# A change to a kernel

A Trainium2 kernel in Tile. Each change is traced through the code before it is run; then its result is given, and at the end why.

## The inputs

From the reference program:

~~~python
D_MODEL = 1024
BATCH = 1
SEQ = 256
DEPTH = 1
CHUNK = 64
EPS = 1e-6
RWKV_HEAD = 64
RWKV_HEADS = 8
RWKV_WIDTH = RWKV_HEADS * RWKV_HEAD
DECAY_LORA = 64
ICLR_LORA = 64
GATE_LORA = 128
GN_EPS = 64e-5
MLSTM_HEADS = 4
MLSTM_DK = 64
MLSTM_DV = 128
MLSTM_QK = MLSTM_HEADS * MLSTM_DK
MLSTM_WIDTH = MLSTM_HEADS * MLSTM_DV
CONV_WIDTH = 4
GATE_SOFTCAP = 15.0
MIX_WIDTH = RWKV_WIDTH + MLSTM_WIDTH
RWKV_COLS = 3 * RWKV_WIDTH + DECAY_LORA + ICLR_LORA + GATE_LORA
MLSTM_COLS = 2 * MLSTM_QK + 2 * MLSTM_WIDTH + 2 * MLSTM_HEADS
IN_COLS = RWKV_COLS + MLSTM_COLS
N_GROUPS = 4
EXPERTS_PER_GROUP = 8
N_EXPERTS = N_GROUPS * EXPERTS_PER_GROUP
TOP_K = 2
D_EXPERT = 256
DEPTH_2 = 2
N_EVEN = (DEPTH_2 + 1) // 2
N_ODD = DEPTH_2 // 2
GLA_HEADS = 4
GLA_DK = 64
GLA_DV = 128
GLA_RANK = 16
GLA_TAU = 16.0
GLA_CHUNK = 64
GLA_QK = GLA_HEADS * GLA_DK
GLA_V = GLA_HEADS * GLA_DV
SWA_HEADS = 8
SWA_KV_HEADS = 2
SWA_HEAD_DIM = 64
SWA_GROUP = SWA_HEADS // SWA_KV_HEADS
WINDOW = 128
def setup_inputs(seed=0):
    out = dict(first_inputs(seed))
    for name, value in second_inputs(seed + 1).items():
        if name != "x":
            out[name + "_2"] = value
    return out
def setup_inputs(seed=0):
    import zlib
    import numpy as np
    out = dict(_drawn_inputs(seed))
    spreads = {}
    factors = {'ada_b': 4.535,
     'mix_norm_w': 8.0,
     'rwkv_w_up': 25.304,
     'rwkv_k_k': 200.0,
     'rwkv_k_a': 4.478,
     'rwkv_gn_w': 64.0,
     'rwkv_gn_b': 200.0,
     'mlstm_conv_b': 200.0,
     'mlstm_i_b': 64.0,
     'mlstm_hn_w': 64.0,
     'ffn_norm_w': 34.528,
     'moe_b_group': 64.0,
     'moe_b_router': 64.0,
     'final_norm_w': 2.718,
     'gla_b_gate_2': 8.0,
     'gla_norm_w_2': 23.933,
     'attn_sinks_2': 200.0,
     'rwkv_w0': 8.0,
     'mlstm_conv_w': 8.0,
     'mlstm_f_b': 8.0,
     'ada_b_2': 2.956,
     'rel_bias_2': 20.594,
     'pool_scale_2': 5.947}
    for name, (base, spread) in spreads.items():
        noise = np.random.default_rng([zlib.crc32(name.encode()), seed]).standard_normal(out[name].shape)
        drawn = base * np.exp(spread * noise) if base else spread * noise
        out[name] = __import__('jax').numpy.asarray(drawn.astype(out[name].dtype))
    for name, factor in factors.items():
        out[name] = (out[name] * factor).astype(out[name].dtype)
    return out
~~~

## The kernel

This version passes the check below. Parts that the changes do not touch are left out, as marked.

~~~python
from contextlib import ExitStack
import numpy as np
import concourse.bass as bass
import concourse.tile as tile
from concourse import mybir
from concourse._compat import with_exitstack
F32 = mybir.dt.float32
F32R = mybir.dt.float32r
BF16 = mybir.dt.bfloat16
U32 = mybir.dt.uint32
I32 = mybir.dt.int32
AF = mybir.ActivationFunctionType
ALU = mybir.AluOpType
AX = mybir.AxisListType
PSUM = bass.MemoryType.PSUM
T = 256
D = 1024
EPS = 1e-6
GN_EPS = 64e-5
DECAY = float(np.exp(-0.5))
NEG = -1e30
LEVELS = (16, 32)
NWSLOT = 8
NSPLIT = 3
# ... lines 25 to 30 stand in the diff
    ("rwkv_k_a", 4), ("rwkv_r_k", 4), ("rwkv_gn_w", 4), ("rwkv_gn_b", 4), ("mlstm_conv_w", 16),
    ("mlstm_conv_b", 4), ("mlstm_hn_w", 4),
    ("norm_w_2", 32), ("gla_b_gate_2", 2), ("gla_norm_w_2", 1), ("pool_scale_2", 8),
]
VEC_OFF = {}
_o = 0
for _n, _r in VEC_ROWS:
    VEC_OFF[_n] = _o
    _o += _r
assert _o <= 128
def shape_constants():
    parts = []
    off = {}
    def put(name, a):
        a = np.asarray(a, np.float32)
        full = np.zeros((128, a.shape[1]), np.float32)
        full[: a.shape[0]] = a
        off[name] = (sum(p.shape[1] for p in parts), a.shape[1])
        parts.append(full)
    i = np.arange(128)
    j64 = np.arange(64)
    put("ident", np.eye(128))
    same = (i[:, None] // 64 == i[None, :] // 64).astype(np.float32)
    put("hsel", (i[:, None] // 64 == np.arange(2)[None, :]).astype(np.float32))
    put("late", np.zeros((128, 0)))
    put("bd", same)
    put("bdc", np.eye(128) - same / 64.0)
    s = (i % 64)[:, None]
    t = j64[None, :]
    strict = (t > s).astype(np.float32)
    incl = (t >= s).astype(np.float32)
    put("mask_si", np.concatenate([strict, incl], 1))
    put("eye64", (t == s).astype(np.float32))
    low = np.arange(16)[None, :] > np.arange(16)[:, None]
    put("neg_low16", np.broadcast_to(-low.astype(np.float32).reshape(1, 256), (128, 256)))
    for l in LEVELS:
        put(f"lev{l}", ((s // (2 * l) == t // (2 * l)) & (s // l < t // l)).astype(np.float32))
    rst = np.ones((128, T), np.float32)
    rst[:, ::64] = 0.0
    put("reset64", rst)
    put("negmask", np.where(i[:, None] <= np.arange(T)[None, :], 0.0, NEG))
    put("triu", (i[:, None] <= i[None, :]).astype(np.float32))
    put("striu", (i[:, None] < i[None, :]).astype(np.float32))
    put("iota32", np.broadcast_to(np.arange(32), (128, 32)))
    put("slots", np.broadcast_to(np.where(np.arange(32) < CAP, np.arange(32), -7), (128, 32)))
    put("gla_mask", incl)
    dist = np.arange(128)
    big = 16 + (np.log(np.maximum(dist, 1) / 16.0) / np.log(8.0) * 16).astype(np.int32)
    bucket = np.where(dist < 16, dist, np.minimum(big, 31))
    put("buckets", (np.arange(32)[:, None] == bucket[None, :]).astype(np.float32))
    put("ident_rev", np.eye(128)[::-1])
    put("pool", np.zeros((128, 0)))
    for w in (2, 4, 8, 16):
        t = np.arange(BAND)[None, :]
        d = t - i[:, None]
        win = ((d >= 0) & (d < w)).astype(np.float32)
        put(f"band{w}", win / np.float32(w) - (d == 0))
        t = t[:, :16]
        put(f"head{w}", win[:, :16] / np.minimum(t + 1, w).astype(np.float32) - (d[:, :16] == 0))
    return np.concatenate(parts, 1), off
CONST, COFF = shape_constants()
NEARLY, NCONST = COFF["late"][0], COFF["pool"][0]
class Net:
    def __init__(self, ctx, tc, I, const, out, dbg=None):
        self.tc, self.nc, self.I, self.out = tc, tc.nc, I, out
        self.dbg = dbg or {}
        self.cpool = ctx.enter_context(tc.tile_pool(name="const", bufs=1))
        self.wpool = ctx.enter_context(tc.tile_pool(name="wslots", bufs=NWSLOT))
        self.spool = ctx.enter_context(tc.tile_pool(name="wsplit", bufs=NSPLIT))
        self.tpool = ctx.enter_context(tc.tile_pool(name="work", bufs=NT4))
        self.mpool = ctx.enter_context(tc.tile_pool(name="misc", bufs=2))
        self.psum = ctx.enter_context(tc.tile_pool(name="psum", bufs=1, space=PSUM))
        self.dpool = ctx.enter_context(tc.tile_pool(name="scratch", bufs=1, space=bass.MemoryType.DRAM))
        self.const_ap = const
        self.lanes, self.done = [[], []], set()
# ... lines 106 to 116 left out
    def step(self, lane):
        name, gen = self.lanes[lane][0]
        if next(gen, None) is None:
            self.done.add(name)
            self.lanes[lane].pop(0)
# ... lines 122 to 124 left out
    def arrival(self):
        n = len(self.freed) - NWSLOT
        return max(self.loaded, self.freed[n] if n >= 0 else 0.0) + LOAD
    def fill(self, gap):
        end = self.now + gap
        while self.now < end:
# ... lines 131 to 137 left out
            else:
                break
        self.now = max(self.now, end)
    def need(self, *names):
        for n in names:
            lane = next((i for i in range(2) if any(m == n for m, _ in self.lanes[i])), None)
            while n not in self.done:
                self.step(lane)
    def hi(self, n=400):
        return self.tc.high_priority(offset=n)
    def dump(self, name, t, idx=None):
        if name in self.dbg:
            d = self.dbg[name]
            self.nc.gpsimd.dma_start(d if idx is None else d[idx], t)
# ... lines 152 to 154 left out
    def ps(self, name, tag="mm"):
        return self.psum.tile([128, 512], F32, name=name, tag=tag, bufs={"mm": 7, "ada": 1}[tag])
    def t4(self, name, dt=F32):
        return self.tpool.tile([128, 1024], dt, name=name, tag="t4")
# ... lines 159 to 163 left out
    def slot(self):
        self.loaded = self.arrival()
        self.freed.append(self.loaded)
        return self.wpool.tile([128, 2048], F32, name="w", tag="w")
# ... lines 168 to 171 left out
    def split(self, w, perm=None):
        nc = self.nc
        h = self.spool.tile([128, 1024], F32R, name="wh", tag="wh")
        l = self.spool.tile([128, 1024], F32R, name="wl", tag="wl")
        if perm is None:
            nc.scalar.copy(h, w)
            nc.vector.tensor_sub(l, w, h)
        else:
            (src, dst), n = perm, 1024 // 512
            for i in range(n):
                s = slice(i * 512, (i + 1) * 512)
                nc.scalar.copy(dst(h[:, s]), src(w[:, s]))
                nc.vector.tensor_sub(dst(l[:, s]), src(w[:, s]), dst(h[:, s]))
        return h, l
    def setup(self):
        nc, I = self.nc, self.I
# ... lines 188 to 218 left out
    def setup_rest(self):
        nc, I = self.nc, self.I
        cp = self.cpool
        small = lambda dst, src: self.small.append((dst, src))
# ... lines 223 to 235 left out
        for i, n in enumerate(("mlstm_i_b", "mlstm_f_b")):
# ... lines 237 to 242 left out
    def small_loads(self):
        for dst, src in self.small[:3]:
            self.nc.sync.dma_start(dst, src)
# ... lines 246 to 290 left out
    def ada_load(self, srcs, k):
        n = 2048 // len(srcs)
        w = self.slot()
        for i, ap in enumerate(srcs):
# ... lines 295 to 297 left out
    def ada_steps(self, which, srcs, rows, name, out):
# ... lines 299 to 309 left out
        self.ada_cols(acc, rows, name, out)
        yield 2.9
    def ada_cols(self, p, rows, name, out):
# ... lines 313 to 317 left out
        if rows:
# ... lines 319 to 321 left out
            for i, r0 in enumerate(rows):
# ... lines 323 to 335 left out
    def ada_vector(self, which, srcs, rows, name, out):
        nc = self.nc
        acc = None
        for k in range(8):
            w = self.ada_load(srcs, k)
            acc = w if acc is None else acc
# ... lines 342 to 353 left out
        self.ada_cols(p, rows, name, out)
    def ada_gate(self, m, half, name):
        g = self.t4(name)
        for i in range(2):
            p = self.ps("pgate")
            for j in range(4):
                o = 8 * half + 4 * i + j
                self.mm(p[:, j * 128:(j + 1) * 128], m[:, o:o + 1].to_broadcast([128, 128]), self.c("ident"),
                        start=True, stop=True)
            self.nc.scalar.copy(g[:, i * 512:(i + 1) * 512], p)
        return g
# ... lines 365 to 396 left out
    def modulate(self, banks, scale, shift, parts=True):
        nc = self.nc
        H = []
# ... lines 400 to 402 left out
        for b, p in enumerate(banks):
# ... lines 404 to 425 left out
    def cols(self, W, c0, n, perm=None, kcs=range(8)):
        self.jobs.append(self.col_pieces(W, c0, n, perm, kcs))
    def col_pieces(self, W, c0, n, perm, kcs):
        nc = self.nc
        per = 2048 // n
        v = W.rearrange("(k p) n -> p k n", p=128)
        for k0 in range(kcs.start, kcs.stop, per):
            w = self.slot()
# ... lines 434 to 440 left out
    def ahead(self, n=1):
        while len(self.pieces) < n and self.jobs:
            p = next(self.jobs[0], None)
            if p is None:
                self.jobs.pop(0)
            else:
                self.pieces.append(p)
    def piece(self):
        self.ahead(2)
        return self.pieces.pop(0)
# ... lines 451 to 453 left out
        for _ in range(n // 128):
# ... lines 455 to 469 left out
    def tok_steps(self, n, lhs, banks, start=True, stop=True):
        nc = self.nc
        for m in range(n // 2):
            for i, (kc, h, l) in enumerate(self.piece()):
# ... lines 474 to 483 left out
        for _ in gen:
# ... lines 485 to 503 left out
    def rwkv_prep(self, H, S):
# ... lines 505 to 515 left out
        for _ in range(4):
            next(kg)
        self.fill(0)
        def up(w, rhs, evac, name):
# ... lines 520 to 527 left out
        up(wa_up[0:64, :], th[0:64, :], lambda h, p: nc.scalar.activation(
            sw[:, h * T:(h + 1) * T], p, AF.Sigmoid, bias=self.vec("rwkv_w0", h)), "pw")
        av = self.t4("av")
        up(wa_up[64:128, :], lora[64:128, 0:T], lambda h, p: nc.scalar.activation(
# ... lines 532 to 575 left out
        self.need("r")
# ... lines 577 to 579 left out
        def gate():
            g = S["g"] = self.t4("g")
            up(g_up, sgd, lambda h, p: nc.scalar.copy(g[:, h * T:(h + 1) * T], p), "pg")
        S["gate"] = gate
# ... lines 584 to 597 left out
    def rwkv_core(self, S):
# ... lines 599 to 608 left out
        def pairs(cp, hh, o):
            src = (bt, kt)[o]
            p = self.ps("pab")
            for hp in range(4):
                for cc in range(2):
                    c = 2 * cp + cc
                    self.mm(p[P(cc), hp * 128:(hp + 1) * 128], ch(src, hp, c)[P(hh)],
# ... lines 616 to 631 left out
        def chores():
            def turned(src, dst):
                for cp in range(2):
                    p = self.ps("ptk")
                    for hp in range(4):
                        nc.tensor.transpose(p[:, hp * 128:(hp + 1) * 128], src(hp)[:, cp * 128:cp * 128 + 128], ident)
                    nc.scalar.copy(dst(cp), p.rearrange("p (u j) -> p u j", j=64))
                    yield
            def tok(n):
                t = t512[n] = self.t4("tk" + n).rearrange("p (cp u j) -> p cp u j", cp=2, j=64)
                src = S[n]
                yield from turned(lambda hp: src[:, hp * T:(hp + 1) * T], lambda cp: t[:, cp])
# ... lines 644 to 648 left out
            self.need("v")
# ... lines 650 to 677 left out
        for j in range(1, 15):
# ... lines 679 to 684 left out
            if j % 5 == 4:
                next(chore, None)
# ... lines 687 to 706 left out
        for cp in range(2):
# ... lines 708 to 713 left out
            next(chore, None)
# ... lines 715 to 721 left out
        for li, lev in enumerate(LEVELS):
            lm = self.c(f"lev{lev}")[:, None, :].to_broadcast([128, 8, 64])
            last = li == len(LEVELS) - 1
            for cp in range(2):
                p = product("pg", cp, aab, U)
                nc.vector.tensor_mul(u8(G, cp), p.rearrange("p (u s) -> p u s", s=64), lm)
                self.fill(0.5)
            next(chore, None)
            for cp in range(2):
                half = slice(cp * 512, (cp + 1) * 512)
                pu = product("pu", cp, Tm, G)
                pt = None if last else product("pt", cp, G, Tm)
                nc.vector.tensor_sub(U[:, half], U[:, half], pu)
                if not last:
                    nc.vector.tensor_sub(Tm[:, half], Tm[:, half], pt)
                next(chore, None)
                self.fill(0.5)
        for _ in chore:
            pass
        vt, bk, kk = t512["v"], t512["bt"], t512["kt"]
        W = []
        for cp in range(2):
# ... lines 744 to 752 left out
            w = self.t4("W")
            for half in range(2):
                p = self.ps("pw")
                for ui in range(4):
                    u = 4 * half + ui
# ... lines 758 to 761 left out
                nc.scalar.activation(w[:, half * 512:(half + 1) * 512], p, AF.Copy, scale=-1.0)
                self.fill(1.2)
            W.append(w.rearrange("p (u x j) -> p u x j", x=2, j=64))
# ... lines 765 to 768 left out
        for cc in range(2):
            cps = [cp for cp in range(2) if 2 * cp + cc in (1, 2)]
            p = self.ps("pm")
            for hp in range(4):
                for hh in range(2):
                    cp = cps[0]
                    u = 2 * hp + hh
                    self.mm(p[P(hh), hp * 64:(hp + 1) * 64], W[cp][P(cc), u, 0], bk[P(cc), cp, u],
# ... lines 777 to 782 left out
            for i, cp in enumerate(cl):
                for hp in range(4):
                    for hh in range(2):
# ... lines 786 to 789 left out
                        self.mm(o, bk[P(cc), cp, u], W[cp][P(cc), u, 1], start=False, stop=True,
                                         skip_group_check=True)
            for i, cp in enumerate(cl):
# ... lines 793 to 796 left out
            for i, cp in enumerate(cl):
                for hp in range(4):
                    for hh in range(2):
                        u = 2 * hp + hh
                        self.mm(p[P(hh), (i * 4 + hp) * 64:(i * 4 + hp + 1) * 64], W[cp][P(cc), u, 0],
                                         ABK[cp, hh][P(cc), 0, hp, 1], start=True, stop=True)
            for i, cp in enumerate(cl):
# ... lines 804 to 810 left out
            p = self.ps("py")
            for hp in range(4):
                for hh in range(2):
                    for cp in range(2):
                        u = 2 * hp + hh
                        o = p[P(hh), (hp * 2 + cp) * 64:(hp * 2 + cp + 1) * 64]
                        self.mm(o, W[cp][P(cc), u, 1], ABK[cp, hh][P(cc), 0, hp, 1],
# ... lines 818 to 826 left out
        for c in range(1, 4):
            zn = zt[:, c % 2]
            lam = S["lam"][:, :, c - 1:c].to_broadcast([128, 4, 64])
            if Z is None:
# ... lines 831 to 916 left out
    def mlstm_core(self, S):
# ... lines 918 to 932 left out
        u = m("gu", 4)
# ... lines 934 to 949 left out
        at = m("ga", 4)
# ... lines 951 to 1042 left out
    def add_gated(self, banks, c, ss=None):
# ... lines 1044 to 1046 left out
        for a in range(2):
            nc.vector.tensor_mul(t[:, a * 512:(a + 1) * 512], banks[a], self.gate[:, cols])
        for a in range(2):
            nc.vector.tensor_add(self.x[:, a, cols], self.x[:, a, cols], t[:, a * 512:(a + 1) * 512])
            if ss is not None:
                self.squares(ss, a, c, self.x[:, a, cols])
    def out_proj_half(self, W, H, half, banks, start, ss=None):
        for c in range(2):
            self.cols(W, c * 512, 512, kcs=range(4 * half, 4 * half + 4))
# ... lines 1056 to 1066 left out
        nc, I = self.nc, self.I
# ... lines 1068 to 1159 left out
        one_hot(0, 8)
        S["xg"] = self.gather(S, 0)
        one_hot(8, 24)
        nc.vector.reciprocal(wt[:, :, 0:1], wt[:, :, 0:1])
        nc.vector.tensor_mul(wt[:, :, 1:2], wt[:, :, 0:1], e1)
        nc.vector.tensor_mul(w8, w8, wt[:, :, :, None].to_broadcast([128, 2, 2, 8]))
        nc.vector.tensor_add(b8, w8[:, :, 0], w8[:, :, 1])
        cw = S["cw"] = small("cw", 2, 32)
        nc.vector.tensor_mul(cw.rearrange("p a (g e) -> p a g e", g=4), b8[:, :, None, :].to_broadcast([128, 2, 4, 8]), ohb)
        mx1 = S["mx"] = small("omx", 1)
        nc.vector.tensor_reduce(mx1, pos.rearrange("p a e -> p (a e)"), axis=AX.X, op=ALU.max)
        return S
    def gather(self, S, g):
        xg = [self.t4("xg") for _ in range(2)]
        cols = slice(g * 128, g * 128 + 256)
        for jp in range(4):
            p = self.ps("pxg")
            for i in range(2):
                j = 2 * jp + i
                n = 0
                for a in range(2):
                    for part in (S["xh"], S["xl"]):
                        self.mm(p[:, i * 256:(i + 1) * 256], part[a][:, j * 128:(j + 1) * 128], S["OH"][a][:, cols],
                                start=(i == 0 and n == 0), stop=(n == 3), skip_group_check=True)
                        n += 1
            for i in range(2):
                j = 2 * jp + i
                o = xg[j // 4][:, (j % 4) * 256:(j % 4 + 1) * 256]
                sc, sh = S["scale"][:, j:j + 1], S["shift"][:, j:j + 1]
                if i == 0:
                    self.nc.vector.tensor_scalar(o, p[:, 0:256], sc, sh, op0=ALU.mult, op1=ALU.add)
                else:
                    self.nc.scalar.activation(o, p[:, 256:512], AF.Identity, scale=sc, bias=sh)
        return xg
    def slot_weights(self, S):
        nc = self.nc
        ow = [self.t4("OHw") for _ in range(2)]
        for a in range(2):
            nc.gpsimd.tensor_tensor(ow[a].rearrange("p (e s) -> p e s", s=32),
                                    S["OH"][a].rearrange("p (e s) -> p e s", s=32),
                                    S["cw"][:, a, :, None].to_broadcast([128, 32, 32]), op=ALU.mult)
        yield
        OT = S["OT"] = [self.t4("OT", F32R) for _ in range(2)]
        for q in range(4):
            p = self.ps("pot")
            for i in range(2):
                g = 2 * q + i
                for a in range(2):
                    self.mm(p[:, i * T + a * 128:i * T + a * 128 + 128], S["OH"][a][:, g * 128:(g + 1) * 128],
                            self.ident_r, start=True, stop=True)
            nc.scalar.copy(OT[q // 2][:, (q % 2) * 512:(q % 2 + 1) * 512], p)
        cwp = self.ps("pcw")
        for g in range(8):
            for a in range(2):
                self.mm(cwp[:, g:g + 1], ow[a][:, g * 128:(g + 1) * 128], self.ones[:, 0:1],
                        start=(g == 0 and a == 0), stop=(a == 1), skip_group_check=True)
        cws = S["cws"] = self.mpool.tile([128, 8], F32, name="cws", tag="cws", bufs=1)
        nc.vector.tensor_copy(cws, cwp[:, 0:8])
        p = self.ps("pov")
        nc.tensor.transpose(p[0:1, 0:128], S["mx"], self.c("ident"))
        m1 = self.mpool.tile([1, 1], F32, name="om1", tag="om1", bufs=1)
        nc.vector.tensor_reduce(m1, p[0:1, 0:128], axis=AX.X, op=ALU.max)
        fi = S["flag"] = self.mpool.tile([1, 1], I32, name="ofl", tag="ofl", bufs=1)
        nc.vector.tensor_scalar(fi, m1, CAP - 0.5, None, op0=ALU.is_gt)
        yield
    def overflow(self, S, gate):
        nc, tc, I = self.nc, self.tc, self.I
        mp = self.mpool
        pos, cw = S["pos"], S["cw"]
        fl = nc.values_load(S["flag"][0:1, 0:1], engines=mybir.ALL_ENGINES, min_val=0, max_val=1)
        with tc.If(fl != 0):
            co = mp.tile([128, 2, 32], F32, name="cwo", tag="cwo", bufs=1)
            nc.vector.scalar_tensor_tensor(co, pos, CAP - 0.5, cw, op0=ALU.is_gt, op1=ALU.mult)
            cd = self.dpool.tile([32, 128, 2], F32, name="cwo_d")
            nc.gpsimd.dma_start(cd.rearrange("e p a -> p a e"), co, allow_slow_non_contiguous=True)
            yo = [self.t4("yov") for _ in range(2)]
            for a in range(2):
                nc.vector.memset(yo[a], 0.0)
            with tc.For_i(0, 32, 1) as e:
                part = lambda t: self.spool.tile([128, 1024], F32, name="wo", tag=t)
                wg, wu, wd = ([part("wh"), part("wl")] for _ in range(3))
                for w, n in ((wg, "moe_w_gate"), (wu, "moe_w_up")):
                    for i in range(2):
                        nc.gpsimd.dma_start(w[i].rearrange("p (o q) -> p o q", o=1),
                                            I[n][0, bass.ds(e, 1)].rearrange("o (p j) n -> p o (j n)", j=8)
                                            [:, :, i * 1024:(i + 1) * 1024])
                for i in range(2):
                    nc.gpsimd.dma_start(wd[i].rearrange("p (o n) -> p o n", o=1),
                                        I["moe_w_down"][0, bass.ds(e, 1)][:, i * 128:(i + 1) * 128]
                                        .rearrange("o p n -> p o n"))
                cc = mp.tile([128, 1, 2], F32, name="ccol", tag="occ", bufs=1)
                nc.gpsimd.dma_start(cc, cd[bass.ds(e, 1)].rearrange("o p a -> p o a"))
                for a in range(2):
                    pg = self.ps("pog")
                    for m, w in enumerate((wg, wu)):
                        for j in range(8):
                            o = (j % 4) * T + a * 128
                            self.mm(pg[:, m * 256:(m + 1) * 256], S["hT"][j // 4][:, o:o + 128],
                                             w[j // 4][:, (j % 4) * 256:(j % 4 + 1) * 256], start=(j == 0 and m == 0), stop=(j == 7),
                                             skip_group_check=True)
                    t = self.t4("ovt")
                    sg, act, aT = t[:, 0:256], t[:, 256:512], t[:, 512:768]
                    nc.scalar.activation(sg, pg[:, 0:256], AF.Sigmoid)
                    nc.vector.tensor_mul(act, sg, pg[:, 0:256])
                    nc.vector.tensor_mul(act, act, pg[:, 256:512])
                    nc.vector.tensor_scalar(act, act, cc[:, 0, a:a + 1], None, op0=ALU.mult)
                    pT = self.ps("poT")
                    for k in range(2):
                        nc.tensor.transpose(pT[:, k * 128:(k + 1) * 128], act[:, k * 128:(k + 1) * 128], self.c("ident"))
                    nc.scalar.copy(aT, pT[:, 0:256])
                    for c in range(2):
                        py = self.ps("poy")
                        for k in range(2):
                            self.mm(py, aT[:, k * 128:(k + 1) * 128],
                                             wd[k][:, c * 512:(c + 1) * 512],
                                             start=(k == 0), stop=(k == 1))
                        s = slice(c * 512, (c + 1) * 512)
                        nc.vector.tensor_add(yo[a][:, s], yo[a][:, s], py)
# ... lines 1278 to 1323 stand in the diff
            nc.vector.tensor_mul(t, sg, p[:, 0:256])
            nc.vector.tensor_mul(t, t, p[:, 256:512])
            return t
        def down(g, t):
            pT = self.ps("paT")
            for k in range(2):
                nc.tensor.transpose(pT[:, k * 128:(k + 1) * 128], t[:, k * 128:(k + 1) * 128], self.c("ident"))
            aT = self.t1("aT")
            nc.scalar.copy(aT, pT[:, 0:256])
            yh, yl = self.t4("mh", F32R), self.t4("ml", F32R)
            cwg = S["cws"][:, g:g + 1]
            for c in range(2):
                py = self.ps("pyd")
# ... lines 1337 to 1348 stand in the diff
                    o = S["OT"][g // 4][:, (g % 4) * T + a * 128:(g % 4) * T + a * 128 + 128]
                    self.mm(acc[a, c], o, yh[:, s], start=(g == 0), stop=False)
                    self.mm(acc[a, c], o, yl[:, s], start=False, stop=(g == 7))
                if g == 7:
# ... lines 1353 to 1359 stand in the diff
            gate_up(g, 0, p)
            if g == 0:
                next(weights)
            if g > 0:
                down(g - 1, prev)
            gate_up(g, 1, p)
            prev = act(p)
            if g == 0:
                next(weights)
            if g % 2 == 1 and g < 7:
                S["xg"] = self.gather(S, g + 1)
            next(chores, None)
            self.hook(g)
        down(7, prev)
    def final_norm(self, ss, w_row, out):
        for a in range(2):
            self.nc.vector.scalar_tensor_tensor(out(a), self.x[:, a], self.rstd(ss, a), w_row, op0=ALU.mult, op1=ALU.mult)
    def attn_consts(self):
        nc, I = self.nc, self.I
        cp = self.cpool
        self.sink = cp.tile([128, 8], F32, name="sink")
        nc.gpsimd.dma_start(self.sink, I["attn_sinks_2"].to_broadcast([128, 8]))
        self.wglr = cp.tile([128, 8, 16], F32, name="wglr")
        nc.gpsimd.dma_start(self.wglr, I["attn_w_in_2"][0].rearrange("(k p) n -> p k n", p=128)[:, :, 1536:1552])
        self.wgg = cp.tile([16, 256], F32, name="wgg")
        nc.gpsimd.dma_start(self.wgg, I["gla_w_gate_2"][0])
        self.gmask = cp.tile([128, 64], I32, name="gmask")
        nc.vector.tensor_copy(self.gmask, self.c("gla_mask"))
        rb = cp.tile([32, 8], F32, name="relb")
        nc.gpsimd.dma_start(rb, I["rel_bias_2"])
        yield
        p = self.ps("prb")
        self.mm(p[:, 0:8], self.c("buckets")[0:32, :], rb, start=True, stop=True)
        bv = cp.tile([128, 8], F32, name="bvec")
        nc.vector.tensor_copy(bv, p[:, 0:8])
        rows = self.t4("brow")
        nc.gpsimd.memset(rows[0:8, 0:384], NEG)
        p = self.ps("prr")
        self.mm(p[0:8, 0:128], bv, self.c("ident_rev"), start=True, stop=True)
        nc.vector.tensor_copy(rows[0:8, 128:256], p[0:8, 0:128])
        brow = self.dpool.tile([8, 384], F32, name="brow_d")
        nc.gpsimd.dma_start(brow, rows[0:8, 0:384])
        yield
        self.bias_d = self.dpool.tile([2, 128, 1024], F32, name="bias_d")
        for i in range(2):
            f = self.t4("bflip")
            src = bass.AP(tensor=brow.tensor, offset=brow.offset + 4 * i * 384, ap=[[1, 128], [384, 4], [1, 256]])
            nc.gpsimd.dma_start(f.rearrange("p (h k) -> p h k", h=4), src)
            yield
            t = self.t4("bias")
            for j in range(2):
                p = self.ps("pbf")
                self.mm(p, self.c("ident_rev"), f[:, j * 512:(j + 1) * 512], start=True, stop=True)
                nc.scalar.copy(t[:, j * 512:(j + 1) * 512], p)
            nc.gpsimd.dma_start(self.bias_d[i], t)
    def load_bias(self):
        t = [self.t4("bias") for _ in range(2)]
        for i in range(2):
            self.nc.gpsimd.dma_start(t[i], self.bias_d[i])
        return t
    def attn_in(self, H, S):
        nc, I = self.nc, self.I
        W = I["attn_w_in_2"][0]
        self.cols(W, 2064, 256)
        src = lambda t: t.rearrange("p (g i d) -> p i g d", g=2, i=4)
        dst = lambda t: t.rearrange("p (i g d) -> p i g d", g=2, i=4)
        self.cols(W, 1552, 512, (src, dst))
        for c0 in (0, 512, 1024):
            self.cols(W, c0, 512)
        self.ahead(1)
        p = self.ps("pgl")
        for kc in range(8):
            self.mm(p[0:16, 0:T], self.wglr[:, kc], H[kc // 4][0][:, (kc % 4) * T:(kc % 4 + 1) * T],
                             start=(kc == 0), stop=(kc == 7))
# ... lines 1434 to 1466 left out
        for _ in range(2):
# ... lines 1468 to 1496 left out
        def gate():
# ... lines 1498 to 1505 left out
        self.later("gg", gate())
    def gla(self, S):
# ... lines 1508 to 1511 left out
        at = self.t4("gat")
# ... lines 1513 to 1589 left out
        self.need("gg")
# ... lines 1591 to 1595 left out
    def swa(self, S, bias):
# ... lines 1597 to 1648 left out
        live = {}
        for n in range(len(order) + 3):
            if n < 8:
                live[n] = scores(*order[n])
            if 0 <= n - 3 < 8:
                values(*order[n - 3], live.pop(n - 3)[0])
# ... lines 1655 to 1660 left out
    def row_pieces(self, W, r0):
        nc = self.nc
        for half in range(2):
            w = self.slot()
            r = r0 + half * 256
            nc.sync.dma_start(w.rearrange("p (k n) -> p k n", k=2), W[r:r + 256, :].rearrange("(k p) n -> p k n", p=128))
            for k in range(2):
                h, l = self.split(w[:, k * 1024:(k + 1) * 1024])
                yield [(half * 2 + k, h, l)]
# ... lines 1670 to 1675 left out
    def mlp(self, H, ss, last):
# ... lines 1677 to 1679 left out
        for g in range(9):
# ... lines 1681 to 1696 left out
            if pend is not None:
                gp, ph, pl = pend
                def half(kc, h, l, c):
# ... lines 1700 to 1707 left out
                for _ in range(2 if gp == 7 else 4):
                    (kc, h, l), = self.piece()
                    for c in range(2):
                        half(kc, h, l, c)
            pend = cur
        ends = [self.piece()[0] for _ in range(2)]
        for c in range(2):
            for kc, h, l in ends:
                half(kc, h, l, c)
            self.add_gated([banks[0, c], banks[1, c]], c, ss)
        return r
    def pool_load(self):
        I = self.I
# ... lines 1721 to 1723 left out
        w = self.pool_w = self.slot()
# ... lines 1725 to 1757 left out
                h, l = (t[:, o:o + 256] for t in WS[c])
                for a in range(2):
                    ts = slice(o + a * 128, o + a * 128 + 128)
                    ob = banks[c][a][:, (gi % 2) * 256:(gi % 2 + 1) * 256]
                    self.mm(ob, hh[c][:, ts], h, start=(kc == 0 and gi % 2 == 0), stop=False, skip_group_check=True)
                    self.mm(ob, hh[c][:, ts], l, start=False, stop=False, skip_group_check=True)
                    self.mm(ob, hl[c][:, ts], h, start=False, stop=(kc == 1), skip_group_check=True)
            if gi % 2:
                self.add_gated(banks[c], c, ss)
        for gi in range(6):
            if gi < 4:
                pooled(gi)
            if gi > 1:
                product(gi - 2)
    def ada1(self, a, b, name, out, tokens=True):
        W = self.I["ada_w"][0]
        srcs = [W[:, 1024 * a:1024 * a + 1024], W[:, 1024 * b:1024 * b + 1024]] if b != a + 1 else \
            [W[:, 1024 * a:1024 * a + 2048]]
        self.later(name, self.ada_steps(0, srcs, [2 * a, 2 * b] if tokens else None, name, out), lane=1)
    def ada2(self, l, s, name, out):
        W = self.I["ada_w_2"][l, s]
        r = 12 + 6 * (2 * l + s)
        def steps():
            yield from (self.ada_vector if l else self.ada_steps)(1, [W[:, 0:2048]], [r, r + 2], name, out)
            out["sc"] = self.combine(out["m"], "norm_w_2", (2 * l + s) * 8, name + "s")
        self.later(name, steps(), lane=1)
    def ada2_gates(self, l, name, out):
        r = 12 + 12 * l + 4
        srcs = [self.I["ada_w_2"][l, s][:, 2048:3072] for s in range(2)]
        self.later(name, (self.ada_vector if l else self.ada_steps)(1, srcs, [r, r + 6], name, out), lane=1)
    def run(self):
        nc, I = self.nc, self.I
        A = {n: {} for n in ("m", "g1", "f", "00", "g20", "01", "10", "g21", "11")}
        self.setup()
        gen = self.ada_steps(0, [I["ada_w"][0][:, 0:2048]], [0, 2], "ada_m", A["m"])
        self.setup_rest()
        next(gen), next(gen)
        ss = self.ss()
        for a in range(2):
            for c in range(2):
                self.squares(ss, a, c, self.x[:, a, c * 512:(c + 1) * 512])
        xt = self.turn(self.normed(ss))
        self.all(gen)
        W = I["w_in"][0]
        for c0, n in ((1536, 256), (512, 512), (0, 512), (1024, 512), (1792, 512), (2304, 512), (2816, 512)):
            self.cols(W, c0, n)
        self.ahead(1)
        p = self.ps("pvec")
        nc.tensor.transpose(p[:, 0:8], self.mixw, self.c("ident")[0:8, 0:8])
        m = A["m"]["m"]
        sc = self.cpool.tile([128, 8], F32, name="sc_m")
        nc.vector.scalar_tensor_tensor(sc, m[:, 8:16], 1.0, p[:, 0:8], op0=ALU.add, op1=ALU.mult)
        H = self.modulate(xt, sc, m)
        self.setup_vectors()
        S, M = {}, {}
        self.later("mg", self.mlstm_gates(H, M))
        self.later("r", self.mixer_steps("r", 512, 0, H, S))
        self.later("v", self.mixer_steps("v", 512, 8, H, S))
        self.later("mqk", self.mlstm_qk(H, M))
        self.later("mv", self.mlstm_v(H, M))
        self.later("mo", self.mlstm_o(H, M))
        self.ada1(2, 5, "g1", A["g1"])
        self.ada1(3, 4, "f", A["f"], tokens=False)
        self.ada2(0, 0, "ada00", A["00"])
        self.ada2_gates(0, "gates20", A["g20"])
        self.ada2(0, 1, "ada01", A["01"])
        self.mark("H")
        self.rwkv_prep(H, S)
        self.mark("prep")
        Y = self.rwkv_core(S)
        self.mark("core")
        S["gate"]()
        yr = self.rwkv_out(S, Y)
        self.dump("yr", yr)
        self.mark("out")
# ... lines 1833 to 1851 stand in the diff
        mf = A["f"]["m"]
        scf = self.cpool.tile([128, 8], F32, name="sc_f")
        nc.vector.scalar_tensor_tensor(scf, mf[:, 8:16], 1.0, self.fnw, op0=ALU.add, op1=ALU.mult)
        R = self.route(ss, scf, mf)
        R["gate"] = A["g1"]["m"]
        ss = self.ss()
        late = {}
        def hook(g):
            if g == 4:
                late["fw"] = self.bcast_row(I["final_norm_w"].rearrange("(o d) -> o d", o=1), "fw")
            if g == 6:
                late["bias"] = self.load_bias()
        self.hook = hook
        self.moe(R, ss)
        self.dump("x2", self.x)
        y = [self.t4("y") for _ in range(2)]
        xn = [self.t4("xn") for _ in range(2)]
        sy = self.mpool.tile([128, 2], F32, name="sy", tag="sy", bufs=1)
        r1s = []
        for a in range(2):
            nc.vector.tensor_mul(y[a], self.x[:, a], late["fw"])
            junk = self.t4("junk")
            nc.scalar.activation(junk, y[a], AF.Square, accum_out=sy[:, a:a + 1])
            r1 = self.rstd(ss, a)
            r1s.append(r1)
            q = self.mpool.tile([128, 4], F32, name="q12", tag="q12", bufs=2)
            nc.vector.tensor_mul(q[:, 0:1], r1, r1)
            nc.vector.tensor_mul(q[:, 1:2], q[:, 0:1], sy[:, a:a + 1])
            self.first_half(q[:, 1:2])
            self.rsqrt(q[:, 2:3], q[:, 1:2])
            nc.vector.tensor_mul(q[:, 3:4], r1, q[:, 2:3])
            nc.vector.tensor_scalar(xn[a], y[a], q[:, 3:4], None, op0=ALU.mult)
        self.need("ada00")
        H = self.modulate(self.turn(xn), A["00"]["sc"], A["00"]["m"])
        for a in range(2):
            nc.scalar.activation(self.x[:, a], y[a], AF.Copy, scale=r1s[a])
        self.dump("x3", self.x)
        S = {}
        self.attn_in(H, S)
        osw = self.swa(S, late["bias"])
        self.dump("os", osw)
        self.need("gqk", "gv", "gates20")
        self.gate = self.ada_gate(A["g20"]["m"], 0, "g00")
        HH = [None, self.split_act(osw)]
        banks = {}
        self.later("po", self.out_proj_half(I["attn_w_out_2"][0], HH, 1, banks, True))
        og = self.gla(S)
        self.dump("og", og)
        self.need("po")
        HH[0] = self.split_act(og)
        ss = self.ss()
        self.all(self.out_proj_half(I["attn_w_out_2"][0], HH, 0, banks, False, ss))
        self.dump("x4", self.x)
        self.mlp_announce(I["mlp_w1_2"][0], I["mlp_w2_2"][0])
        self.ahead(1)
        self.need("ada01")
        self.gate = self.ada_gate(A["g20"]["m"], 1, "g01")
        H = self.norm_T(ss, A["01"]["sc"], A["01"]["m"])
        ss = self.ss()
        self.ada2(1, 0, "ada10", A["10"])
        self.ada2_gates(1, "gates21", A["g21"])
        self.ada2(1, 1, "ada11", A["11"])
        def last():
            self.need("ada10", "gates21")
            self.pool_load()
            g = self.ada_gate(A["g21"]["m"], 0, "g10")
            self.nc.gpsimd.tensor_tensor(g, g, self.pool_scale, op=ALU.mult)
            return g
        gate = self.mlp(H, ss, last)
        self.dump("x5", self.x)
        self.gate = gate
        xn = self.normed(ss)
        ss = self.ss()
        self.pool_mixer(xn, A["10"]["sc"], ss)
        self.dump("x6", self.x)
        self.mlp_announce(I["mlp_w1_2"][1], I["mlp_w2_2"][1])
        self.ahead(1)
        self.need("ada11")
        self.gate = self.ada_gate(A["g21"]["m"], 1, "g11")
        H = self.norm_T(ss, A["11"]["sc"], A["11"]["m"])
# ... lines 1932 to 1943 left out
_INS = ['x', 'c', 'ada_w', 'ada_b', 'mix_norm_w', 'w_in', 'rwkv_mu', 'rwkv_w0', 'rwkv_w_up', 'rwkv_a0', 'rwkv_a_up',
        'rwkv_g_up', 'rwkv_k_k', 'rwkv_k_a', 'rwkv_r_k', 'rwkv_gn_w', 'rwkv_gn_b', 'mlstm_conv_w', 'mlstm_conv_b',
        'mlstm_i_b', 'mlstm_f_b', 'mlstm_hn_w', 'w_out', 'ffn_norm_w', 'moe_w_group', 'moe_b_group', 'moe_w_router',
        'moe_b_router', 'moe_w_gate', 'moe_w_up', 'moe_w_down', 'final_norm_w', 'c_2', 'norm_w_2', 'ada_w_2',
# ... lines 1948 to 1950 left out
def kernel(**inputs):
# ... lines 1952 to 1955 left out
    for name in _INS:
        a = np.ascontiguousarray(inputs[name])
        arrays[f"in_{name}_dram"] = a
        args[name] = nc.dram_tensor(f"in_{name}_dram", a.shape, mybir.dt.from_np(a.dtype), kind="ExternalInput").ap()
    arrays["in_const_dram"] = CONST
    const = nc.dram_tensor("in_const_dram", CONST.shape, F32, kind="ExternalInput").ap()
    out = nc.dram_tensor("out_0_dram", _OUTS[0][0], F32, kind="ExternalOutput").ap()
# ... lines 1963 to 1966 left out
~~~

## The check

Each version is built for the chip and then run in the instruction-level simulator with its race detector on. The run must end, and the outputs must be finite and agree with the reference within bounds. A version can fail by a data race, a semaphore race, a deadlock, NaN or inf, wrong values, a read of memory that it has not written, or a refusal by the build. The simulator fills memory that was never written with NaN and refuses most reads of bytes that still belong to an earlier tile. Tile gives a tile its slot at its first write; tiles of one tag take their slots in the order in which the code first writes them, while other ready work may be reordered; a deadlock over slots is found when the kernel is built.

## Change 1, to the kernel above

~~~diff
--- before.py
+++ after.py
@@ -25,6 +25,7 @@
 LOAD = 2.91
 NT4 = 22
 CAP = 32
+MOE_AHEAD = 5
 BAND = 143
 VEC_ROWS = [
     ("rwkv_mu", 14), ("rwkv_w0", 4), ("rwkv_a0", 4), ("rwkv_k_k", 4),
@@ -1278,46 +1279,67 @@
             for a in range(2):
                 nc.vector.tensor_mul(yo[a], yo[a], gate)
                 nc.vector.tensor_add(self.x[:, a], self.x[:, a], yo[a])
-    def moe_loads(self):
-        I = self.I
-        Wg, Wu, Wd = I["moe_w_gate"][0], I["moe_w_up"][0], I["moe_w_down"][0]
-        w = self.moe_w = {}
-        def rows(W, key):
-            w[key] = self.slot()
-            self.nc.sync.dma_start(w[key], W.rearrange("(p j) n -> p (j n)", j=8))
-        def down(e):
-            w["d", e] = self.slot()
-            self.nc.sync.dma_start(w["d", e].rearrange("p (k n) -> p k n", k=2), Wd[e].rearrange("(k p) n -> p k n", p=128))
+    def moe_order(self):
         for g in range(9):
             for ep in range(2):
                 if g < 8:
                     for e in (4 * g + 2 * ep, 4 * g + 2 * ep + 1):
-                        rows(Wg[e], ("g", e))
-                        yield
-                        rows(Wu[e], ("u", e))
-                        yield
+                        yield "gate", e
+                        yield "up", e
                 if g > 0 and ep == 0:
                     for e in range(4 * g - 4, 4 * g):
-                        down(e)
-                        yield
+                        yield "down", e
+    def moe_loads(self):
+        nc, I = self.nc, self.I
+        self.moe_w, self.moe_free = {}, NWSLOT
+        for n, (kind, e) in enumerate(self.moe_order()):
+            spare = 0 <= n - NWSLOT < MOE_AHEAD
+            while not spare and self.moe_free == 0:
+                yield
+            W = I["moe_w_" + kind][0, e]
+            src = W.rearrange("(k p) n -> p k n", p=128) if kind == "down" else \
+                W.rearrange("(h p j) n -> p h (j n)", h=1, j=8)
+            if spare:
+                if n - NWSLOT < NSPLIT:
+                    w = [self.spool.tile([128, 1024], F32, name="we", tag=t) for t in ("wh", "wl")]
+                else:
+                    w = [self.t4("we") for _ in range(2)]
+                for h in range(2):
+                    v = src[:, h] if kind == "down" else src[:, 0, h * 1024:(h + 1) * 1024]
+                    nc.sync.dma_start(w[h], v)
+            else:
+                w = self.slot()
+                self.moe_free -= 1
+                if kind == "down":
+                    nc.sync.dma_start(w.rearrange("p (k n) -> p k n", k=2), src)
+                else:
+                    nc.sync.dma_start(w, src[:, 0])
+                w = [w[:, 0:1024], w[:, 1024:2048]]
+            self.moe_w[kind, e] = (w, spare)
+            yield
+    def moe_use(self, kind, e, half):
+        w, spare = self.moe_w[kind, e]
+        return w[half]
+    def moe_done(self, *keys):
+        for k in keys:
+            self.moe_free += not self.moe_w.pop(k)[1]
+        while self.moe_free > 0:
+            if next(self.expert_loads, self) is self:
+                break
     def moe(self, S, ss):
         nc = self.nc
-        w = self.moe_w
         acc = {(a, c): self.ps("pacc") for a in range(2) for c in range(2)}
         chores = self.attn_consts()
         weights = self.slot_weights(S)
-        def more(n):
-            for _ in range(n):
-                next(self.expert_loads, None)
         def gate_up(g, ep, p):
             for j in range(8):
                 for m in range(2):
                     for e in (2 * ep, 2 * ep + 1):
                         lo = (j % 4) * 256 + (g % 2) * 128 + 32 * e
                         self.mm(p[32 * e:32 * e + 32, m * 256:(m + 1) * 256], S["xg"][j // 4][:, lo:lo + 32],
-                                w["gu"[m], 4 * g + e][:, j * 256:(j + 1) * 256],
+                                self.moe_use(("gate", "up")[m], 4 * g + e, j // 4)[:, (j % 4) * 256:(j % 4 + 1) * 256],
                                 start=(j == 0 and m == 0), stop=(j == 7), skip_group_check=True)
-            more(4)
+            self.moe_done(*((k, 4 * g + 2 * ep + i) for i in range(2) for k in ("gate", "up")))
         def act(p):
             sg, t = self.t1("sgm"), self.t1("actm")
             nc.scalar.activation(sg, p[:, 0:256], AF.Sigmoid)
@@ -1337,12 +1359,12 @@
                 for k in range(2):
                     for e in range(4):
                         self.mm(py[32 * e:32 * e + 32, :], aT[:, k * 128 + 32 * e:k * 128 + 32 * e + 32],
-                                w["d", 4 * g + e][:, k * 1024 + c * 512:k * 1024 + (c + 1) * 512],
+                                self.moe_use("down", 4 * g + e, k)[:, c * 512:(c + 1) * 512],
                                 start=(k == 0), stop=(k == 1))
                 s = slice(c * 512, (c + 1) * 512)
                 nc.scalar.activation(yh[:, s], py, AF.Copy, scale=cwg)
                 nc.vector.scalar_tensor_tensor(yl[:, s], py, cwg, yh[:, s], op0=ALU.mult, op1=ALU.subtract)
-            more(4)
+            self.moe_done(*(("down", 4 * g + e) for e in range(4)))
             for c in range(2):
                 s = slice(c * 512, (c + 1) * 512)
                 for a in range(2):
@@ -1353,7 +1375,7 @@
                     self.add_gated([acc[a, c] for a in range(2)], c, ss)
         prev = None
         for g in range(8):
-            if g == 1:
+            if g == 2:
                 self.gate = self.ada_gate(S["gate"], 1, "g_f")
                 self.overflow(S, self.gate)
             p = self.ps("pgu")
@@ -1833,19 +1855,19 @@
         HH, banks = [self.split_act(yr), None], {}
         self.need("mg", "mqk", "mv", "mo")
         core, po = self.mlstm_core(M), self.out_proj_half(I["w_out"][0], HH, 0, banks, True)
+        self.need("g1")
+        self.gate = self.ada_gate(A["g1"]["m"], 0, "g_m")
         for _ in core:
             next(po, None)
-        self.need("g1")
-        self.gate = self.ada_gate(A["g1"]["m"], 0, "g_m")
         self.all(po)
         self.dump("ym", M["out"])
         HH[1] = M["parts"]
         ss = self.ss()
         self.expert_loads = self.moe_loads()
-        for _ in range(3):
+        for _ in range(NWSLOT - 4):
             next(self.expert_loads)
         self.all(self.out_proj_half(I["w_out"][0], HH, 1, banks, False, ss))
-        for _ in range(4):
+        for _ in range(4 + MOE_AHEAD):
             next(self.expert_loads)
         self.dump("x1", self.x)
         self.need("f")
~~~

### Trace

1. The diff, hunk by hunk.
- `MOE_AHEAD = 5` is new.
- `moe_order` yields the keys. `moe_loads` now puts loads n = 8..12 into spare tiles: `spool` tags "wh"/"wl" for 8..10, and "t4" pairs for 11 and 12. All other loads go to `slot()`, tag "w", counted by `moe_free`.
- `moe_use` and `moe_done` replace direct indexing and `more(4)`.
- `gate_up` and `down` read half tiles of 1024 columns.
- `overflow` and the gate `g_f` move from g == 1 to g == 2.
- In `run`, `need("g1")` and the gate `g_m` move ahead of the mlstm core. Preloads become 4 before the second half of the projection and 9 after it.

2. Load order by hand. Group 0 gives n = 0..7: gate0, up0, gate1, up1, gate2, up2, gate3, up3. Group 1 gives 8..11 = gate4, up4, gate5, up5; 12..15 = down0..3; 16..19 = gate6, up6, gate7, up7. Group 2 gives 20..23 = gate8, up8, gate9, up9; 24..27 = down4..7; 28..31 = gate10 through up11. The spares are therefore gate4, up4, gate5 (spool) and up5, down0 (t4).

3. Does the generator stall or run short? Four nexts issue n = 0..3 and take `moe_free` from 8 to 4. Nine more issue n = 4..7 (count 0) and n = 8..12, for which `spare` skips the wait. The pre-yield in `while not spare and self.moe_free == 0` is not entered during these.
- `gate_up(0,0)` frees 4, so n = 13..16 load.
- `gate_up(0,1)` frees 4, so 17..20 load.
- `gate_up(1,0)` reads 8..11, all loaded; `not True` adds 0.
- `down(0)` reads 12..15, loaded; it frees 3, so 21..23 load.
- `gate_up(1,1)` reads 16..19 and frees 4, so 24..27 load.
- `gate_up(2,0)` reads 20..23, then 28..31 load. `down(1)` reads 24..27, then 32..35 load. `gate_up(2,1)` reads 28..31.
From here eight tiles stay in rotation. At the end, `next(self.expert_loads, self) is self` breaks the loop. Every key exists before `moe_use` looks it up.

4. Layout. Gate W is [1024, 256]; `"(h p j) n -> p h (j n)"` with h=1, j=8 gives [128, 1, 2048], and `src[:, 0]` is the old `(p j)` view. Half h holds j = 4h..4h+3, and the read is `j // 4` with `(j % 4) * 256`, the same element as the old `j * 256`. Down W [256, 1024] becomes [128, 2, 1024]; half k with `c * 512` equals the old `k * 1024 + c * 512`. The views match, and dtype stays F32 in every tile. `part` in `overflow` already draws F32 tiles of [128, 1024] from these tags, so slot size does not grow.

5. Does `overflow` deadlock on the spool? It needs three "wh" and three "wl". The spares fill all three of each. Their last reader is `gate_up(1,0)`, in iteration g == 1. At g == 1, before that call, the old place would have waited on a release that comes later. The new place, `if g == 2:`, lies after it, so the spool tiles can be released before the If block.

6. `overflow` now sits among open accumulations: `acc` takes four "mm" banks, first written in `down(0)` during g == 1. The tag has 7. `ada_gate` needs two at a time at most, and the loop body's pog, poT, poy need three; the old `pgu` is read out by `act(p)` before. 4 + 3 = 7 fits, each tile has its own bank, and the accumulating groups keep their bits since `first_mm` clears only the written bank, as the Trainium skill's PSUM page states. The new value in `self.x` is added before `add_gated` at g == 7, so the sum is unchanged, and `self.gate` is set before both readers.

7. Tag "t4", 22 slots. Visible at g == 0: xh, xl (4), hT (2), OH (2), xg (2), ow (2), OT (2), spares (4), which is 18. At g == 1, up5 leaves after `gate_up(1,0)`, then `down(0)` adds yh, yl and lets down0 go. `ow` is dead after the cws product. The gather at the end of g == 1 adds 2. At g == 2: xh, xl 4, hT 2, OH 2, xg 2, OT 2, g_f 1, yo 2, ovt, plus chores: under 22. Route's and the mlstm core's own temporaries are in left-out lines, so their peaks, with g_m held through the core, cannot be totalled.

8. Does anything else take "wh"/"wl" between the spare loads and `gate_up(1,0)`? `split` is called from projection pieces. `out_proj_half(..., 1, ...)` is run to its end by `self.all` before the nine loads, and no `cols` is queued until `attn_in`, which follows `moe`. `gather`, `slot_weights` and `attn_consts` show no spool use. Route's body is partly left out.

9. Does `need("f")` want a "w" slot after all eight are held? Formerly 3 + 4 = 7 left one free; now 8 are held until `gate_up(0,0)`. If steps of "f" remain, `ada_load` calls `slot()`, whose release needs `gate_up(0,0)`, which needs `route(ss, scf, mf)`: a cycle. Lane 1 holds g1, then f. The moved `need("g1")` completes g1 before the core. Whether f finishes before the eight tiles are held depends on lines left out; the printed lines do not show a pending step. Steps of "ada00" taken early would only wait on `gate_up(0,0)`, which does not need them.

10. The move of `ada_gate(A["g1"]["m"], 0, "g_m")`: `need("g1")` directly precedes it, so its input exists; it takes "mm" banks before `banks` in po are written. Reader `add_gated` comes later, and no other gate is assigned in the printed lines between.

11. Weighing: counting, layout, spool order and PSUM all close. The riskiest access is the three spool spares against `overflow`, closed by `if g == 2:`. The residual risk is a slot deadlock through "f" or a hidden t4 peak, neither shown by the printed lines. The forecast is a pass.

Verdict before the run: it passes the check (chance of passing: 70 in 100).

### Result

The version deadlocked.

~~~text
DeadlockException: Deadlock detected!
Tile pog_3253 (needed by I-3218, BassTileConditionalBlock from kernel.py::1231) is waiting for a slot of tag 'mm' of pool 'psum' (bufs=7); only 4 of that tag's slots are held (by pacc_2858, pacc_2859, pacc_2860, pacc_2861), but this control-flow block can't start until as many are free as its body uses.
Tile w_3358 (needed by I-3359, InstDMACopy from kernel.py::1316) is waiting for a slot of tag 'w' (without tag= or offset=, a tile's tag is its name) of pool 'wslots' (bufs=8); all of that tag's slots are held by w_2945, w_3075, w_3077, w_3079, w_3121, w_3123, w_3125, w_3127.
If the tiles on a line above must be live at the same time, raise bufs= for their tag or give some of them another tag.
  line 1985, in kernel: with tile.TileContext(nc) as tc:
~~~

## Trying a fix

The first message line puts the conditional block of `overflow` behind four held "mm" banks, `pacc_2858` to `pacc_2861`. `down(0)` writes them at g == 1, and they stay open until g == 7; change 1 moved the block to g == 2. Three banks are free, but the body writes `pog`, `poT` and two `poy` for each `a`, eight tiles, so it likely wants all seven. Step 6 counted three. The "w" line follows from this: `w_3358` is load 28, whose slot comes from `gate_up(2, 0)`, behind the block. The block must follow `gate_up(1, 0)`, which frees the spool spares, and the end of `pgu`, yet precede the first `acc` write. Splitting `down` before its `acc` products opens that point after `act(p)` at g == 1.

~~~diff
--- before.py
+++ after.py
@@ -1366,4 +1366,5 @@
                 nc.vector.scalar_tensor_tensor(yl[:, s], py, cwg, yh[:, s], op0=ALU.mult, op1=ALU.subtract)
             self.moe_done(*(("down", 4 * g + e) for e in range(4)))
+            yield
             for c in range(2):
                 s = slice(c * 512, (c + 1) * 512)
@@ -1376,7 +1377,4 @@
         prev = None
         for g in range(8):
-            if g == 2:
-                self.gate = self.ada_gate(S["gate"], 1, "g_f")
-                self.overflow(S, self.gate)
             p = self.ps("pgu")
             gate_up(g, 0, p)
@@ -1384,7 +1382,13 @@
                 next(weights)
             if g > 0:
-                down(g - 1, prev)
+                rest = down(g - 1, prev)
+                next(rest)
             gate_up(g, 1, p)
             prev = act(p)
+            if g == 1:
+                self.gate = self.ada_gate(S["gate"], 1, "g_f")
+                self.overflow(S, self.gate)
+            if g > 0:
+                next(rest, None)
             if g == 0:
                 next(weights)
@@ -1393,5 +1397,6 @@
             next(chores, None)
             self.hook(g)
-        down(7, prev)
+        for _ in down(7, prev):
+            pass
     def final_norm(self, ss, w_row, out):
         for a in range(2):
~~~

At the new place `pgu` has been read, no `pacc` tile has been written, and the spool spares have had their last read, so "mm", "wh" and "wl" can empty before the block. Load order is unchanged, and loads up to 27 need only earlier readers. The new cost is `yh` and `yl` held across the block; the visible "t4" count is about 17 to 19 of 22. Temporaries in left-out lines are the remaining risk, and a pass is likely. Chance of passing: 82 in 100.

The patched version passed the check.

The run confirms that the block can start at g == 1 after `act(p)`; the patched version was not run on a chip. It cures the fault and keeps the spares. "likely wants all seven" stays a reading, and so does the claim that the block must follow the end of `pgu`: with a need below seven, `pgu` could stay live across it. That the block must precede the first `acc` write rests only on a need above three. The patch gives up the earlier issue of the `acc` products for `down(0)` to `down(6)`; the iterations after g == 1 did not need that, and `down(7, prev)` still runs straight through.

## Why change 1 failed

As the message puts it, this control-flow block can't start until as many of tag 'mm''s slots are free as its body uses; the message gives no number. The need is above three, since three was too few, and at most seven, since the earlier kernel started the same body on seven slots. There, `if g == 1:` protected these lines: it came before `down(0, ...)`, and a tile takes its slot at its first write.

On a chip. The build stops while the instructions are being ordered, so no program exists and nothing reaches a chip.

The trace in hindsight. Step 6 went wrong. It quoted the right tiles, "4 + 3 = 7 fits", but took three names as the block's whole need, which the run refuted. It never asked what must be free before a conditional block may start, although the body's calls stand under `for a in range(2)` and `for c in range(2)`.

Step 5 is right that `if g == 2:` closes the spool risk, yet the same line puts the block after the first write of `acc`. Step 11 repeats the error of step 6 where it says that PSUM closes, and so leaves the "mm" slots out of its residual risk.

Step 7 counted one `ovt` where the body draws two; its visible sum at g == 2 becomes 17, still under 22. Step 9's worry about "f" does not appear in the message, and the patched version passed with those lines kept. Step 3's load counts agree with the message.

To carry over. When a change leaves long-lived tiles held at the entry of a conditional block, count every tile call of that tag in the block's unrolled body against the slots still free at its entry, and treat a larger count as not shown to fit. It is a warning and not the exact need: the earlier kernel made eight such calls on seven slots and passed. Do not count only the names that look live together.
